# A change to a kernel

A Trainium2 kernel in Tile. Each change is traced through the code before it is run; then its result is given, and at the end why.

## The inputs

From the reference program:

~~~python
D_MODEL = 1024
BATCH = 1
SEQ = 256
DEPTH = 2
GRID_W = 64
CTX_LEN = 256
EPS = 1e-6
N_DIR = 2
D_CONV = D_MODEL // 4
D_MLSTM = D_MODEL // 2
D_LRU = D_MODEL // 4
D_MIX = D_CONV + D_MLSTM + D_LRU
CONV_WIDTH = 31
MLSTM_HEADS = 4
MLSTM_HD = D_MLSTM // MLSTM_HEADS
MLSTM_CHUNK = 128
LRU_HEADS = 4
LRU_BW = D_LRU // LRU_HEADS
LRU_CONV_WIDTH = 4
LRU_C = 8.0
SPLITS = (D_CONV, D_CONV, D_MLSTM, D_MLSTM, D_MLSTM, D_MLSTM,
          N_DIR * MLSTM_HEADS, N_DIR * MLSTM_HEADS, D_LRU, D_LRU)
IN_COLS = sum(SPLITS)
N_GROUPS = 4
EXPERTS_PER_GROUP = 4
N_EXPERTS = N_GROUPS * EXPERTS_PER_GROUP
TOP_K = 2
D_EXPERT = 512
kernel_name = 'hybrid_conv_mlstm_rglru_hmoe_dit'
~~~

The reference program's inputs, by name, type and shape:

~~~text
x: float32 [1, 256, 1024]
c: float32 [1, 1024]
ctx: float32 [1, 256, 1024]
c_ctx: float32 [1024]
w_mod: float32 [2, 1024, 6144]
b_mod: float32 [2, 6144]
norm1_g: float32 [2, 1024]
norm2_g: float32 [2, 1024]
w_in: float32 [2, 1024, 3088]
conv_w: float32 [2, 31, 256]
conv_b: float32 [2, 256]
conv_ln_g: float32 [2, 256]
conv_ln_b: float32 [2, 256]
mlstm_b_i: float32 [2, 2, 4]
mlstm_b_f: float32 [2, 2, 4]
mlstm_norm_g: float32 [2, 512]
lru_conv_w: float32 [2, 2, 4, 256]
lru_conv_b: float32 [2, 2, 256]
lru_w_a: float32 [2, 2, 4, 64, 64]
lru_b_a: float32 [2, 2, 256]
lru_w_x: float32 [2, 2, 4, 64, 64]
lru_b_x: float32 [2, 2, 256]
lru_lambda: float32 [2, 2, 256]
w_out: float32 [2, 1024, 1024]
w_rg: float32 [2, 1024, 4]
b_rg: float32 [2, 4]
w_re: float32 [2, 1024, 16]
b_re: float32 [2, 16]
w_gate: float32 [2, 16, 1024, 512]
w_up: float32 [2, 16, 1024, 512]
w_down: float32 [2, 16, 512, 1024]
final_g: float32 [1024]
~~~

## The kernel

This version passes the check below. Parts that the changes do not touch are left out, as marked.

~~~python
from contextlib import ExitStack
import concourse.bass as bass
import concourse.tile as tile
from concourse import mybir
from concourse._compat import with_exitstack
F32 = mybir.dt.float32
F32R = mybir.dt.float32r
I32 = mybir.dt.int32
AF = mybir.ActivationFunctionType
OP = mybir.AluOpType
AX = mybir.AxisListType
P = 128
D = 1024
KC = 8
NE = 16
EPS = 1e-6
BIG = 1e30
DH = 128
NTAP = 31
C_IDENT, C_MB0, C_MB1, C_TRI0, C_TRI1, C_STRICT, C_IOTA = [128 * i for i in range(7)]
C_MISC = 128 * 7
NCONST = C_MISC + 32
RING = 7
OVER = 3
NPE = 1
BP = (2, 3)
ENGS = [mybir.EngineType.PE, mybir.EngineType.Activation, mybir.EngineType.DVE]
RING2 = (2, 4)
ORDER = [4 * g + j for j in range(4) for g in (0, 2, 1, 3)]
@with_exitstack
def hybrid_kernel(ctx, tc, x, c, cx, c_ctx, w_mod, b_mod, norm1_g, norm2_g, w_in, conv_w, conv_b, conv_ln_g,
# ... lines 32 to 35 left out
    V, S, G, T = nc.vector, nc.scalar, nc.gpsimd, nc.tensor
    keep = ctx.enter_context(tc.tile_pool(name="keep", bufs=1))
    ring = ctx.enter_context(tc.tile_pool(name="ring", bufs=RING))
    dram = ctx.enter_context(tc.tile_pool(name="dram", bufs=1, space=bass.MemoryType.DRAM))
    box = {}
    def show(name, ap):
        if dbg is not None and name in dbg:
            nc.sync.dma_start(dbg[name], ap)
    Yd = dram.tile([NE - NPE, P, D], F32, name="Yd", tag="Yd")
    cnt = [0]
    def bank(shape=(P, 512)):
        cnt[0] += 1
        return box["ps"].tile(list(shape), F32, tag="ps", name=f"ps{cnt[0]}", bufs=box["nps"])
    def kt(shape, dt=F32, name=None, tag=None, bufs=1):
        return keep.tile(list(shape), dt, name=name, tag=tag or name, bufs=bufs)
    blob = kt([P, NCONST], name="blob")
    nc.scalar.dma_start(blob[:, 0:P], consts[:, 0:P])
    ident = blob[:, C_IDENT:C_IDENT + P]
    maskb = [blob[:, C_MB0:C_MB0 + P], blob[:, C_MB1:C_MB1 + P]]
    tri = [blob[:, C_TRI0:C_TRI0 + P], blob[:, C_TRI1:C_TRI1 + P]]
    strict = blob[:, C_STRICT:C_STRICT + P]
    iota1 = blob[:, C_IOTA:C_IOTA + P]
    ebase = blob[:, C_MISC:C_MISC + 16]
    desc4 = blob[:, C_MISC + 16:C_MISC + 20]
    mhalf = blob[:, C_MISC + 20:C_MISC + 24]
    onec = blob[:, C_MISC + 24:C_MISC + 25]
    slotc = [blob[:, C_MISC + 25 + h:C_MISC + 26 + h] for h in range(2)]
    def halves(a):
        return a[0].rearrange("(i p) d -> p i d", p=P)
    def hload(a, name, tag, pool=None):
        t = (pool or keep).tile([P, 2, D], F32, name=name, tag=tag, bufs=1)
        nc.sync.dma_start(t, halves(a))
        return t
    def pair(tag, name, dt=F32):
        return [kt([P, 4, 512], dt, name=f"{name}{h}", tag=f"{tag}{h}") for h in "ab"]
    ones = kt([P, P], name="ones")
    V.memset(ones, 1.0)
    def rows(a, s, **kw):
        return a.rearrange(s, **kw)
    r1 = "l (k p) -> (l k) p"
    r2 = "l d (k p) -> (l d k) p"
    groups = [
        [("c", rows(c, "o (k p) -> (o k) p", p=P)), ("cc", rows(c_ctx, "(k p) -> k p", p=P))],
        [("bm0", rows(b_mod[0], "(k p) -> k p", p=P)), ("n1", rows(norm1_g, r1, p=P)),
         ("n2", rows(norm2_g, r1, p=P)), ("cb", rows(conv_b, r1, p=P)), ("lg", rows(conv_ln_g, r1, p=P)),
         ("lb", rows(conv_ln_b, r1, p=P)), ("lcb", rows(lru_conv_b, r2, p=P))],
        [("bm1", rows(b_mod[1], "(k p) -> k p", p=P)), ("ba", rows(lru_b_a, r2, p=P)),
         ("bx", rows(lru_b_x, r2, p=P)), ("lam", rows(lru_lambda, r2, p=P)),
         ("lcw", rows(lru_conv_w, "l d j (k p) -> (l d j k) p", p=P))],
        [("cw", rows(conv_w, "l j (k p) -> (l j k) p", p=P))],
    ]
    col = {}
    rtall = kt([P, 4, P], name="rtall", tag="uLa")
    rts = []
    for gi, grp in enumerate(groups):
        rt = rtall[:, gi]
        o = 0
        for name, ap in grp:
            n = ap.shape[0]
            nc.scalar.dma_start(rt[o:o + n, :], ap)
            col[name] = (gi, o, n)
            o += n
        rts.append((rt, o))
        if gi == 1:
            nc.scalar.dma_start(blob[:, P:], consts[:, P:])
    def columns(gi):
        rt, o = rts[gi]
        pc = kt([P, o], name=f"pc{gi}")
        ps = bank()
        T.transpose(ps[:, :o], rt[:o, :], ident[:o, :o])
        V.tensor_copy(pc, ps[:, :o])
        for name, _ in groups[gi]:
            _, o0, n = col[name]
            col[name] = pc[:, o0:o0 + n]
    cS = kt([P, KC, 32], name="cS")
    V.memset(cS, 0.0)
    cwh = kt([P, 2 * NTAP * 2], name="cwh")
    halfs = {n: kt([P, w], name=f"h_{n}") for n, w in (("lg", 4), ("lb", 4), ("ba", 8), ("bx", 8))}
    scol = kt([P, 8], name="scol")
    snh = kt([P, 8], name="snh")
    def first_columns():
        columns(0)
        S.activation(cS[:, :, 0], col["c"], AF.Silu)
        S.activation(cS[:, :, 1], col["cc"], AF.Silu)
    def other_columns():
        for gi in (1, 2, 3):
            columns(gi)
        V.tensor_scalar(cwh, col["cw"], 0.5, None, op0=OP.mult)
        for name, t in halfs.items():
            V.tensor_scalar(t, col[name], 0.5, None, op0=OP.mult)
        lam = col["lam"]
        lsp = kt([P, 8], name="lsp")
        lt = kt([P, 8], name="lt")
        V.tensor_scalar(lt, lam, -1.0, 0.0, op0=OP.mult, op1=OP.max)
        V.scalar_tensor_tensor(lsp, lam, -1.0, lam, op0=OP.mult, op1=OP.min)
        S.activation(lsp, lsp, AF.Exp)
        S.activation(lsp, lsp, AF.Ln, bias=onec)
        V.tensor_tensor(lsp, lsp, lt, op=OP.add)
        V.tensor_scalar(scol, lsp, -4.0, None, op0=OP.mult)
        V.tensor_scalar(snh, lsp, 2.0, None, op0=OP.mult)
    bif, brt = [], []
    for l in range(2):
        t = kt([P, 16], name=f"bif{l}")
        nc.scalar.dma_start(t[:, 0:8], mlstm_b_i[l].rearrange("d h -> (d h)").partition_broadcast(P))
        nc.scalar.dma_start(t[:, 8:16], mlstm_b_f[l].rearrange("d h -> (d h)").partition_broadcast(P))
        bif.append(t)
        t = kt([P, 20], name=f"brt{l}")
        nc.scalar.dma_start(t[:, 0:4], b_rg[l].partition_broadcast(P))
        nc.scalar.dma_start(t[:, 4:20], b_re[l].partition_broadcast(P))
        brt.append(t)
    modc = [kt([P, 48, 2], name=f"modc{l}") for l in range(2)]
    s1 = [kt([P, KC, 2], name=f"s1_{l}") for l in range(2)]
    s2 = [kt([P, KC, 2], name=f"s2_{l}") for l in range(2)]
    wn = [0]
    def wtile(src, shape, pool=None):
        wn[0] += 1
        t = (pool or ring).tile(list(shape), F32, tag="w", name=f"w{wn[0]}")
        nc.sync.dma_start(t, src)
        return t
    def split(eng, hi, lo, raw):
        S.copy(hi, raw)
        eng.tensor_tensor(lo, raw, hi.bitcast(F32), op=OP.subtract)
    def wsplit(w, a):
        raw = wcols(w, a)
        wn[0] += 1
        hi, lo = [ring.tile([P, KC, 256], F32R, tag="w", name=f"w{wn[0]}{p}") for p in "hl"]
        for hf in range(2):
            sl = slice(4 * hf, 4 * hf + 4)
            split((V, G)[hf], hi[:, sl], lo[:, sl], raw[:, sl])
        return hi, lo
    def wcols(w, a, n=256):
        return wtile(w[:, a:a + n].rearrange("(k p) f -> p k f", p=P), [P, KC, n])
    def mod_mm(l, q, tmp):
        ps = bank()
        for hf in range(2):
            w = wcols(w_mod[l], q * 512 + hf * 256)
            for k in range(KC):
                j = k % 4
                T.matmul(ps[32 * j:32 * j + 32, hf * 256:hf * 256 + 256], cS[:, k, :], w[:, k, :],
                         start=(k < 4), stop=(k >= 4))
        mp = tmp.tile([P, 512], F32, tag="t2", name=f"mp{l}_{q}")
        S.copy(mp, ps)
        return mp
    def mod_fin(l, q, mp):
        ps2 = bank([P, 4, P])
        for f in range(4):
            T.transpose(ps2[:, f, :], mp[:, f * P:f * P + P], ident)
        mc = modc[l][:, 4 * q:4 * q + 4, :]
        V.tensor_reduce(mc, ps2.rearrange("p f (j m) -> p f m j", m=32)[:, :, 0:2, :], axis=AX.X, op=OP.add)
        b = col[f"bm{l}"][:, 4 * q:4 * q + 4]
        V.tensor_tensor(mc, mc, b.unsqueeze(2).to_broadcast([P, 4, 2]), op=OP.add)
    def mod_pair(l, q, tmp):
        mod_fin(l, q, mod_mm(l, q, tmp))
    def mod_scale(dst, l, ch, g):
        for m in range(2):
            V.scalar_tensor_tensor(dst[l][:, :, m], modc[l][:, 8 * ch:8 * ch + 8, m], 1.0,
                                   col[g][:, 8 * l:8 * l + 8], op0=OP.add, op1=OP.mult)
    def gate_rows(l, ch, pool, tag, ms, bufs=1):
        g = {}
        for m in ms:
            t = pool.tile([P, D], F32, tag=tag, name=f"gr{l}_{ch}_{m}", bufs=bufs)
            for hf in range(2):
                ps = bank()
                for f in range(4):
                    k = 8 * ch + 4 * hf + f
                    T.transpose(ps[:, f * P:f * P + P], modc[l][:, k, m:m + 1].to_broadcast([P, P]), ident)
                S.copy(t[:, hf * 512:hf * 512 + 512], ps)
            g[m] = t
        return g
    def rstd_of(h, ss, junk, sq=None):
        if sq is None:
            for i in range(2):
                S.activation(junk[i], h[:, i, :], AF.Square, accum_out=ss[:, 0, i:i + 1])
        else:
            V.tensor_reduce(ss[:, 0, :], sq, axis=AX.X, op=OP.add)
        V.tensor_scalar(ss[:, 1, :], ss[:, 0, :], 1.0 / D, EPS, op0=OP.mult, op1=OP.add)
        G.tensor_tensor(ss[:, 2, :], ss[:, 1, :], mhalf[:, 0:2], op=OP.pow)
        return ss[:, 2]
    def norm_nat(h, xs, r):
        for i in range(2):
            V.tensor_scalar(xs[i], h[i], r[:, i:i + 1], None, op0=OP.mult)
        return xs
    def norm_T(xs, m, l, sc, ch, dst, lo, c0, perm, tmp):
        for kp in range(4):
            ps = bank([P, 2, 2, P])
            for kk in range(2):
                k = 2 * kp + kk
                for i in range(2):
                    T.transpose(ps[:, kk, i, :], xs[i][:, k * P:k * P + P], ident)
            k2 = slice(2 * (kp % 2), 2 * (kp % 2) + 2)
            d = dst[kp // 2][:, k2, c0:c0 + 256]
            if lo is None:
                raw = d
            else:
                cnt[0] += 1
                raw = tmp.tile([P, 2, 256], F32, "t2", f"un{cnt[0]}")
            for kk in range(2):
                k = 2 * kp + kk
                o = raw[:, kk]
                src = ps[:, kk].rearrange("p i t -> p (i t)")
                if perm:
                    o = o.rearrange("p (w r) -> p r w", r=4)
                    src = src.rearrange("p (r w) -> p r w", r=4)
                if kk == 0:
                    S.activation(o, src, AF.Identity, bias=modc[l][:, 8 * ch + k, m:m + 1],
                                 scale=sc[l][:, k, m:m + 1])
                else:
                    V.tensor_scalar(o, src, sc[l][:, k, m:m + 1], modc[l][:, 8 * ch + k, m:m + 1],
                                    op0=OP.mult, op1=OP.add)
            if lo is not None:
                split(V, d, lo[kp // 2][:, k2, c0:c0 + 256], raw)
    def thin1(w, srcs, nt, tmp, name):
        ps = bank()
        n = nt * P
        for si, src in enumerate(srcs):
            for k in range(KC):
                j = k % 4
                T.matmul(ps[32 * j:32 * j + 32, :n], w[:, k, :], src[k // 4][:, k % 4, :n],
                         start=(si == 0 and k < 4), stop=(si == len(srcs) - 1 and k >= 4))
        sb = tmp.tile([P, 512], F32, tag="t2", name=f"{name}s")
        S.copy(sb[:, :n], ps[:, :n])
        return sb
    def thin2(sb, nt):
        ps2 = bank([P, 4, P])
        for i in range(nt):
            T.transpose(ps2[:, i, :], sb[:, i * P:i * P + P], ident)
        return ps2.rearrange("p i (j m) -> p i m j", m=32)[:, 0:nt]
    def mixer(l, hs, fill):
        last = l == 1
        nseq = 1 if last else 2
        NO = 256 * nseq
        nto = 2 * nseq
        with tc.tile_pool(name=f"mx{l}", bufs=1, reuse_waits="tile") as mx, \
                tc.tile_pool(name=f"mp{l}", bufs=1, space=bass.MemoryType.PSUM, reuse_waits="tile") as mps:
            box["ps"], box["nps"] = mps, 8
            NB = {"t2": 4, "t4": 4, "q4": 6, "sm": 4}
            class tmp:
                @staticmethod
                def tile(shape, dt, tag, name, bufs=None):
                    return mx.tile(list(shape), dt, tag=tag, name=name, bufs=bufs or NB[tag])
            def t4(name, shape):
                return tmp.tile(shape, F32, "t4", f"{name}{l}")
            def q4(name, shape):
                return tmp.tile(shape, F32, "q4", f"{name}{l}")
            def t2(name, shape=(P, 512)):
                return tmp.tile(shape, F32, "t2", f"{name}{l}")
            def sm(name, shape, dt=F32, tag=None):
                return mx.tile(list(shape), dt, name=f"{name}{l}", tag=tag or name)
            def pump(n=1):
                for _ in range(n):
                    late = box.pop("late", None)
                    if fill:
                        box["late"] = fill.pop(0)(tmp)
                    if late:
                        late()
            if l == 0:
                first_columns()
                mp0 = mod_mm(0, 0, tmp)
                hs = [hload(x, "xl", "hl"), hload(cx, "xc", "B", mx)]
                other_columns()
                mod_fin(0, 0, mp0)
                mod_pair(0, 1, tmp)
                xs = []
                for m, h in enumerate(hs):
                    x2 = [t4(f"xs{m}{i}", [P, D]) for i in range(2)]
                    xs.append(norm_nat([h[:, i, :] for i in range(2)], x2, rstd_of(h, sm(f"ss{m}", [P, 3, 2]), x2)))
                mod_pair(0, 2, tmp)
                mod_pair(0, 3, tmp)
                mod_scale(s1, 0, 1, "n1")
                uh = pair("uT", f"uh{l}", F32R)
                ul = pair("uL", f"ul{l}", F32R)
                for m in range(2):
                    norm_T(xs[m], m, l, s1, 0, uh, ul, 256 * m, False, tmp)
            else:
                uh, ul = box["u"]
            def U(u, k):
                return u[k // 4][:, k % 4, :]
            def zT(w, c0, n):
                ps = bank()
                hi, lo = w
                j = 0
                for a, b in ((hi, uh), (lo, uh), (hi, ul)):
                    for k in range(KC):
                        T.matmul(ps[:, :n], a[:, k, c0:c0 + P], U(b, k)[:, :n], start=(j == 0), stop=(j == 3 * KC - 1))
                        j += 1
                return ps
            def znat(ws, i):
                ps = bank()
                for hp, (hi, lo) in enumerate(ws):
                    j = 0
                    for a, b in ((hi, uh), (lo, uh), (hi, ul)):
                        for k in range(KC):
                            T.matmul(ps[:, 256 * hp:256 * hp + 256], U(b, k)[:, i * P:i * P + P], a[:, k, :],
                                     start=(j == 0), stop=(j == 3 * KC - 1))
                            j += 1
                return ps
            w0 = box["w0"] if last else [wsplit(w_in[l], 2576)]
            w16 = sm("w16", [P, KC, 32])
            V.memset(w16, 0.0)
            nc.sync.dma_start(w16[:, :, 0:16], w_in[l, :, 2560:2576].rearrange("(k p) e -> p k e", p=P))
            ngh = sm("ngh", [P, 512])
            nc.sync.dma_start(ngh, mlstm_norm_g[l].partition_broadcast(P))
            bd = sm("bd", [P, 2, 2, 2, P])
            V.memset(bd, 0.0)
            for wi, w in enumerate((lru_w_a, lru_w_x)):
                for e in range(2):
                    for d in range(2):
                        nc.sync.dma_start(bd[64 * e:64 * e + 64, wi, d, :, 64 * e:64 * e + 64],
                                          w[l, d].rearrange("(q e) i o -> e i q o", e=2)[e])
            AB = sm("AB", [P, 4, 64])
# ... lines 346 to 351 left out
            LT = sm("LT", [64, 4])
# ... lines 353 to 358 left out
            G.memset(mp, 0.0)
            gt = {}
            def gates1():
                gt["s"] = thin1(w16, [[t.bitcast(F32) for t in u] for u in (uh, ul)], 4, tmp, f"g{l}")
            def gates2():
                pg = thin2(gt["s"], 4)
                V.tensor_reduce(ig, pg[:, :, 0:16, :], axis=AX.X, op=OP.add)
                V.tensor_tensor(ig, ig, bif[l][:, None, :].to_broadcast([P, 4, 16]), op=OP.add)
                V.tensor_scalar(fm, ig[:, :, 8:16], 0.0, None, op0=OP.min)
                V.scalar_tensor_tensor(fe, ig[:, :, 8:16], -1.0, ig[:, :, 8:16], op0=OP.mult, op1=OP.min)
                S.activation(fe, fe, AF.Exp)
                S.activation(fe, fe, AF.Ln, bias=onec)
                for d in range(2):
                    V.tensor_tensor(Lf[:, :, 32 * d:32 * d + 4], fm[:, :, 4 * d:4 * d + 4],
                                    fe[:, :, 4 * d:4 * d + 4], op=OP.subtract)
            def gates3():
                pb = bank([P, 4, 4, 4])
                for d in range(2):
                    T.matmul(pb[:, d], tri[d], Lf[:, :, 32 * d:32 * d + 4], start=True, stop=True)
                    T.matmul(pb[:, 2 + d], ones, Lf[:, :, 32 * d:32 * d + 4], start=True, stop=True)
                for d in range(2):
                    V.tensor_copy(Bn[:, :, 4 * d:4 * d + 4], pb[:, d])
# ... lines 381 to 387 left out
            def gates4():
                AT = t2("AT", (64, 4, P))
# ... lines 390 to 393 left out
                MT = t2("MT", (64, 4, P))
# ... lines 395 to 406 left out
            def gates5():
                pmn = bank([P, 4, 64])
                for i in range(4):
                    T.transpose(pmn[:, i, :], gt["MT"][:, i, :], ident[:64, :64])
                for d in range(2):
                    V.tensor_copy(Mn[:, :, 4 * d:4 * d + 4], pmn[:, :, 32 * d:32 * d + 4])
                V.tensor_tensor(emt, Mn, Bn, op=OP.add)
                S.activation(emt, emt, AF.Exp, scale=-1.0)
            lr = {}
            def lru_taps(ch):
                lr[ch] = xc, th, aa, ti = [q4(f"lr{j}{ch}", [P, 2, 512]) for j in range(4)]
                for d in range(2):
                    ix = (l * 2 + d) * 2 + ch
                    xo = xc[:, d, :].rearrange("p (s t) -> p s t", s=2)
                    for j in range(4):
                        jj = ((l * 2 + d) * 4 + j) * 2 + ch
                        wcol = col["lcw"][:, jj:jj + 1]
                        s0 = j if d == 0 else 6 - j
                        src = xp[:, ch, :, s0:s0 + 256]
                        if j == 0:
                            V.tensor_scalar(xo, src, wcol, col["lcb"][:, ix:ix + 1], op0=OP.mult, op1=OP.add)
                        else:
                            V.scalar_tensor_tensor(xo, src, wcol, xo, op0=OP.mult, op1=OP.add)
# ... lines 430 to 462 left out
            else:
                qT = kt([P, 4, 512], name=f"qT{l}", tag="hl")
            kT = sm("kT", [P, 4, 512], tag="B")
            def z_x(wx):
                gates1()
                for ch in range(2):
                    ps = zT(wx, ch * P, 512)
                    S.copy(xp[:, ch, :, 3:259], ps.rearrange("p (s t) -> p s t", s=2))
                    (gates2, gates3)[ch]()
                    lru_taps(ch)
            def z_conv(wv, wg, between):
                for ch in range(2):
                    pg = zT(wg, ch * P, NO)
                    tg = t2(f"tg{ch}")
                    S.activation(tg[:, :NO], pg[:, :NO], AF.Tanh, scale=0.5)
                    between[2 * ch]()
                    pv = zT(wv, ch * P, NO)
                    V.scalar_tensor_tensor(cb[:, ch, :, 15:271], tg[:, :NO].rearrange("p (s t) -> p s t", t=256), 1.0,
                                           pv[:, :NO].rearrange("p (s t) -> p s t", t=256), op0=OP.add, op1=OP.mult)
                    between[2 * ch + 1]()
            def z_qk(off, dst, n, scl, between):
                for hp in range(2):
                    w = wsplit(w_in[l], off + 256 * hp)
                    for hh in range(2):
                        ps = zT(w, hh * P, n)
                        S.activation(dst[:, 2 * hp + hh, :n], ps[:, :n], AF.Copy, scale=scl)
                        between[2 * hp + hh]()
                    pump()
            def none():
                pass
# ... lines 493 to 518 left out
            def st_tile(i):
                pS = bank([P, 4, P])
                for hd in range(4):
                    T.matmul(pS[:, hd, :], kT[:, hd, i * P:i * P + P], qT[:, hd, i * P:i * P + P],
                             start=True, stop=True)
                STs[i] = tmp.tile([P, 4, P], F32, "st", f"st{l}_{i}", 2)
                S.copy(STs[i], pS)
# ... lines 526 to 532 left out
            def chunk_a(n):
# ... lines 534 to 536 left out
                for d in range(2):
# ... lines 538 to 543 left out
                    nx = tmp.tile([P, 16], F32, "nx", f"nx{l}_{n}_{d}", 6)
# ... lines 545 to 561 left out
                    if outp:
                        X = X2_[:, d]
# ... lines 564 to 575 left out
            def chunk_b(n):
                for d in range(2):
                    i, outp, nx, kw, X, qs = ch_[n, d]
                    Cd = Cs[d]
                    if outp:
                        dn = tmp.tile([P, 8], F32, "dn", f"dn{l}_{n}_{d}", 4)
# ... lines 582 to 622 left out
            def v_tile(i):
                ps = znat(wvs, i)
                S.copy(va[:, i, :, 0:P], ps.rearrange("p (h e) -> p h e", h=4))
# ... lines 626 to 645 left out
            def ln_in():
                for i in range(nto):
                    ps = bank([P, 2, P])
                    for ch in range(2):
                        T.transpose(ps[:, ch, :], acc[:, ch].rearrange("p s t -> p (s t)")[:, i * P:i * P + P], ident)
                    flat = ps.rearrange("p c e -> p (c e)")
                    V.bn_stats(bst[:, i, :], flat)
                    V.bn_aggr(bag[:, i, 0:2], bst[:, i, :])
                    V.tensor_scalar(bag[:, i, 2:3], bag[:, i, 1:2], EPS, None, op0=OP.add)
                    G.tensor_tensor(bag[:, i, 3:4], bag[:, i, 2:3], mhalf[:, 0:1], op=OP.pow)
                    V.tensor_scalar(xnat[:, i, :], flat, bag[:, i, 0:1], bag[:, i, 3:4], op0=OP.subtract, op1=OP.mult)
            def unperm(t, *src):
                if last:
                    return (t.rearrange("p (r w) -> p w r", r=4),
                            *(a.rearrange("p (w r) -> p w r", r=4) for a in src))
                return (t, *src)
# ... lines 662 to 697 left out
            def o_tile(i):
                ps = znat(wos, i)
                ogs[i] = og = t2(f"og{i}")
                S.activation(og, ps, AF.Tanh, scale=0.5)
                V.scalar_tensor_tensor(og, og, 1.0, ngh, op0=OP.add, op1=OP.mult)
            def fin_a(i):
                mst = tmp.tile([P, 4, 6], F32, "mst", f"mst{l}_{i}", 2)
                mag = tmp.tile([P, 4, 4], F32, "mag", f"mag{l}_{i}", 2)
# ... lines 706 to 715 left out
            def fin_b(i):
                ps = bank([P, 4, P])
                for hd in range(4):
                    T.transpose(ps[:, hd, :], hacc[:, i, hd * P:hd * P + P], ident)
                if last:
                    hi, lo = (m.rearrange("p h (r w) -> p h w r", r=4)[:, :, 32 * i:32 * i + 32, :]
                              for m in (mixM[0], mixM[1]))
                    src = ps.rearrange("p h (w r) -> p h w r", r=4)
                    for hd in range(4):
                        split(V, hi[:, hd], lo[:, hd], src[:, hd])
                else:
                    split(V, mixM[0][:, i], mixM[1][:, i], ps)
# ... lines 728 to 751 left out
            def MX(p, k, i):
                if 2 <= k < 6:
                    return mixM[p][:, k - 2, i * P:i * P + P] if last else mixM[p][:, i, k - 2, :]
                return (mixOh, mixOl)[p][:, k % 4, i * P:i * P + P]
# ... lines 756 to 787 left out
    def moe(l, hs, fill):
        last = l == 1
        NT = 2 if last else 4
        NTOK = NT * P
        with tc.tile_pool(name=f"mo{l}", bufs=1, reuse_waits="tile") as mo, \
                tc.tile_pool(name=f"op{l}", bufs=1, space=bass.MemoryType.PSUM, reuse_waits="tile") as ops:
            box["ps"], box["nps"] = ops, 4 if last else 6
            NB = {"t2": 3, "t4": 2, "gr": NT // 2, "sm": 4, "t8": 2, "Y": 2 if last else 3, "Yp": 2}
            yp = "Yp" if last else "t4"
            pec = range(0 if last else NE - NPE, NE)
            def mt(name, shape, dt=F32, tag=None, bufs=1):
                return mo.tile(list(shape), dt, name=f"{name}{l}", tag=tag or name, bufs=bufs)
            class tmp:
                @staticmethod
                def tile(shape, dt, tag, name, bufs=None):
                    return mo.tile(list(shape), dt, tag=tag, name=name, bufs=bufs or NB[tag])
# ... lines 804 to 807 left out
            def ewt(src, shape):
                wn[0] += 1
                ne[0] += 1
                kind = slots[ne[0] % len(slots)]
                if kind == "r":
                    t = ring.tile(list(shape), F32, tag="w", name=f"w{wn[0]}")
                elif kind == "m":
                    t = mo.tile(list(shape), F32, tag="w2", name=f"w{wn[0]}", bufs=RING2[l])
                else:
                    t = kt(shape, name=f"w{wn[0]}", tag=kind)
                nc.sync.dma_start(t, src)
                return t
            def pump(n=1):
                for _ in range(n):
                    late = box.pop("late", None)
                    if fill:
                        box["late"] = fill.pop(0)(tmp)
                    if late:
                        late()
            if not last:
                vh = mt("vh", [P, NT, D], F32R)
            def flush():
                if "late" in box:
                    box.pop("late")()
# ... lines 832 to 845 left out
            def bc(t, n=4):
                return t.unsqueeze(2).to_broadcast([P, NT, n])
            m4 = [mt(f"m4_{j}", [P, NT, 4]) for j in range(6)]
            m1 = [mt(f"m1_{j}", [P, NT]) for j in range(8)]
            def first_max(src, oh, mx_):
                V.tensor_reduce(mx_, src, axis=AX.X, op=OP.max)
                V.tensor_tensor(oh, src, bc(mx_), op=OP.is_ge)
                V.tensor_tensor(oh, oh, d4, op=OP.mult)
                V.tensor_reduce(m1[7], oh, axis=AX.X, op=OP.max)
                V.tensor_tensor(oh, oh, bc(m1[7]), op=OP.is_equal)
# ... lines 856 to 868 left out
            def spread(A, oh):
                V.tensor_tensor(A, ohg.unsqueeze(3).to_broadcast([P, NT, 4, 4]),
                                oh[:, :, None, :].to_broadcast([P, NT, 4, 4]), op=OP.mult)
            V.tensor_tensor(el, oh1, oh2, op=OP.add)
            spread(AA, el)
            AA = AA.rearrange("p i g j -> p i (g j)")
# ... lines 875 to 879 left out
            def onehot(pr):
                P2 = tmp.tile([P, NT, 256], F32R, "t4", f"P2_{l}_{pr}")
                for j in range(2):
                    e = ORDER[2 * pr + j]
                    for i in range(NT):
                        V.tensor_scalar(P2[:, i, j * P:j * P + P], iota1, pm1[:, i, e:e + 1], None, op0=OP.is_equal)
                XT = tmp.tile([P, KC, 256], F32, "t8", f"XT{l}_{pr}")
                st[pr] = XT, P2
# ... lines 888 to 978 left out
            X2 = ops.tile([P, 512], F32, name=f"X2_{l}", tag="X2")
            Y2 = ops.tile([P, 512], F32, name=f"Y2_{l}", tag="Y2")
# ... lines 981 to 983 left out
            if last:
                X1 = ops.tile([P, 512], F32, name="X1", tag="X1")
                Z.append(ops.tile([P, 512], F32, name="Y3", tag="Y3"))
# ... lines 987 to 989 left out
            def ahead(done, less=0):
                while len(wt) < min(6 * NE, 6 * done + len(slots) - less):
                    x, j = divmod(len(wt), 6)
                    e = ORDER[x]
                    if j < 4:
                        w, hf = (w_gate, w_up)[j % 2], j // 2
                        src = w[l, e, 512 * hf:512 * hf + 512, :].rearrange("(k p) f -> p k f", p=P)
                        wt.append(ewt(src, [P, 4, 512]))
                    else:
                        hf = j - 4
                        src = w_down[l, e, 256 * hf:256 * hf + 256, :].rearrange("(k p) f -> p k f", p=P)
                        wt.append(ewt(src, [P, 2, D]))
            def load_w(x):
                g0, u0, g1, u1, d0, d1 = wt[6 * x:6 * x + 6]
                return [g0, g1, u0, u1, d0, d1]
            def gu(x, b, ps, ws):
                XT = st[x // 2][0]
                w, q = (64, 512) if b is None else (32, 256)
                c0 = (x % 2) * P + 32 * (b or 0)
                o0 = 256 * ((b or 0) % 2)
                for k in range(KC):
                    for t in range(P // w):
                        g, f0 = (t, 0) if b is None else (t // 2, 256 * (t % 2))
                        T.matmul(ps[w * t:w * t + w, o0:o0 + q], XT[:, k, c0:c0 + w],
                                 ws[2 * g + k // 4][:, k % 4, f0:f0 + q], start=(k == 0), stop=(k == KC - 1))
            def evac(x, b, ps):
                gs = tmp.tile([P, 512], F32, "t2", f"gs{l}_{x}_{b}")
                if x in pec:
                    V.tensor_tensor(gs.rearrange("p (b f) -> p b f", b=2), ps.rearrange("p (b f) -> p b f", b=2),
                                    Wc[:, x, 2 * b:2 * b + 2].unsqueeze(2).to_broadcast([P, 2, 256]), op=OP.mult)
                else:
                    S.copy(gs, ps)
                return gs
            def act(x, b, gs):
# ... lines 1024 to 1026 left out
                sg = tmp.tile([P, 4, 64], F32, "sg", f"sg{l}_{x}_{b}", 2)
                hT = tmp.tile([P, 4, 64], F32, "hT", f"hT{l}_{x}_{b}", 3)
# ... lines 1029 to 1038 left out
            def down(b, hT, ps, ws):
                w, q = (64, 512) if b == 0 else (32, 256)
                o0 = 256 if b == 2 else 0
                for k in range(4):
                    if b == 0:
                        hk = hT[:, k, :]
                    else:
                        hk = hT[:, 2 * (b - 1) + k % 2, 32 * (k // 2):32 * (k // 2) + 32]
                    for t in range(P // w):
                        T.matmul(ps[w * t:w * t + w, o0:o0 + q], hk, ws[4 + k // 2][:, k % 2, q * t:q * t + q],
                                 start=(k == 0), stop=(k == 3))
            pt_ = {}
            pend = []
            def prep(x):
# ... lines 1053 to 1064 left out
                if last:
                    PT = tmp.tile([P, 2, NT * P], F32R, "PT", f"PT{l}_{x}", 2)
                else:
                    if x == pec[0]:
                        box["PT"] = tmp.tile([P, 2, 2, NT * P], F32R, "t8", f"PT{l}")
                    PT = box["PT"][:, x - pec[0]]
# ... lines 1071 to 1074 left out
            def down_w(b, hT, ws):
                for k in range(4):
                    for h in range(2):
                        r0 = 64 * (h ^ b)
                        T.matmul(Z[h][r0:r0 + 64, :], hT[:, k, :], ws[4 + k // 2][:, k % 2, 512 * h:512 * h + 512],
                                 start=(k == 0), stop=(k == 3))
            def spread_y(x, ms):
                ys = {}
                for m in ms:
                    whole = x == NE - 1
                    if whole:
                        t2 = tmp.tile([P, 2, 512], F32, yp, f"yt{l}_{x}_{m}")
                    for h in range(2):
# ... lines 1088 to 1091 left out
                        t = tmp.tile([P, 512], F32, "Y", f"yt{l}_{x}_{m}{h}")
                        y2 = tmp.tile([P, 2, 512], F32R, yp, f"y2{l}_{x}_{m}{h}")
# ... lines 1094 to 1097 left out
            def totals():
                return [yas[i][:, 0] if yas and i < taken[0] else hs[i // 2][:, i % 2] for i in range(NT)]
            def to_tokens(x, ys, src, dst=None):
                dst = dst or src
                ts = [2 * m + ii for m in range(NT // 2) if (m, 0) in ys for ii in range(2)]
                for i in ts:
                    for h in range(2):
                        ps = bank()
                        pt = pt_[x][:, h, i * P:i * P + P]
                        for j, y in enumerate(ys[i // 2, h]):
                            T.matmul(ps, pt if len(ys[i // 2, h]) == 2 else pt.bitcast(F32), y, start=(j == 0),
                                     stop=(j == len(ys[i // 2, h]) - 1))
                        sl = slice(512 * h, 512 * h + 512)
                        V.tensor_tensor(dst[i][:, sl], src[i][:, sl], ps, op=OP.add)
            def store(x, b, ps, n_s):
                Y = tmp.tile([P, 512], F32, "Y", f"Y{l}_{x}_{b}")
                if b == 0:
                    S.copy(Y, ps)
                    nc.scalar.dma_start(Yd[x, 0:64, :].rearrange("s (h f) -> h s f", f=512), Y)
                else:
                    V.tensor_copy(Y, ps)
                    for c in range(2):
                        s0 = 64 + 32 * c
                        nc.scalar.dma_start(Yd[x, s0:s0 + 32, :].rearrange("s (h f) -> h s f", f=256),
                                            Y[:, 256 * c:256 * c + 256], cond=(n_s > s0))
            def overflow():
                n_any = nc.values_load(cnti[0:1, NE:NE + 1], min_val=0, max_val=NTOK)
                with tc.If(n_any > P):
                    cw = mt("cw", [P, NT, NE + 1])
                    cw2 = mt("cw2", [P, NT, NE])
                    fh = tmp.tile([P, 2, 512], F32, yp, f"fh{l}")
                    V.memset(cw, 0.0)
                    V.scalar_tensor_tensor(cw[:, :, 0:NE], pm1, float(P) + 0.5, Wt, op0=OP.is_gt, op1=OP.mult)
                    with tc.For_i(0, NE, 1) as ei:
                        def lw(w, k, c0):
                            wn[0] += 1
                            t = tmp.tile([P, 512], F32, "Y", f"w{wn[0]}")
                            nc.scalar.dma_start(t, w[l][bass.ds(ei, 1), k * P:k * P + P, c0:c0 + 512]
                                                .rearrange("o p f -> p (o f)"))
                            return t
                        for m in range(NT // 2):
                            for w in (w_gate, w_up):
                                pw = [bank(), bank()]
                                for k in range(KC):
                                    wk = lw(w, k, 0)
                                    vn = tmp.tile([P, 2, P], F32, "sg", f"vn{m}{k}", 2)
# ... lines 1144 to 1150 left out
                                    vk = tmp.tile([P, 2, P], F32, "hT", f"vk{m}{k}", 3)
# ... lines 1152 to 1160 left out
                            for i in range(2):
# ... lines 1162 to 1165 left out
                                ht = tmp.tile([P, 512], F32, "t2", f"ft{m}{i}")
                                V.tensor_copy(ht, pt)
                                hts.append(ht)
                            for hf in range(2):
# ... lines 1170 to 1175 left out
                                for i in range(2):
                                    hh = hs[m][:, i, sl]
                                    yt = tmp.tile([P, 512], F32, "t2", f"fy{m}{hf}{i}")
# ... lines 1179 to 1183 left out
            def fetch():
                Yf = Yd.rearrange("e s d -> (e s) d")
                for i in range(NT):
                    if i % 2 == 0:
                        ya = mt(f"ya{i}", [P, 2, 2, D], tag=("vh", "vl")[i // 2])
                    yas.append(ya[:, i % 2])
                    for cc in range(2):
                        G.indirect_dma_start(out=yas[i][:, cc, :], out_offset=None, in_=Yf,
                                             in_offset=bass.IndirectOffsetOnAxis(ap=rowi[:, cc, i:i + 1], axis=0),
                                             bounds_check=(NE - NPE) * P - 1, oob_is_err=False)
            def gate(ts):
                ps = bank()
                T.matmul(ps[:, 0:2 * NT], ident, wsel.rearrange("p c i -> p (c i)"), start=True, stop=True)
                ws2 = mt(f"ws2{ts[0]}", [P, 2, NT])
                V.tensor_copy(ws2, ps[:, 0:2 * NT].rearrange("p (c i) -> p c i", c=2))
                return ts, ws2
            def take(ts, ws2):
                taken[0] += len(ts)
                for i in ts:
                    h, y = hs[i // 2][:, i % 2, :], yas[i]
                    S.activation(y[:, 0, :], y[:, 0, :], AF.Copy, scale=ws2[:, 0, i:i + 1])
                    for hf in range(2):
                        sl = slice(512 * hf, 512 * hf + 512)
                        V.scalar_tensor_tensor(y[:, 0, sl], y[:, 1, sl], ws2[:, 1, i:i + 1], y[:, 0, sl],
                                               op0=OP.mult, op1=OP.add)
                        V.tensor_tensor(y[:, 0, sl], y[:, 0, sl], gr[i // 2][:, sl], op=OP.mult)
                        G.tensor_tensor(y[:, 0, sl], h[:, sl], y[:, 0, sl], op=OP.add)
            def count(x):
                e = ORDER[x]
                return T.value_load(cnti[0:1, e:e + 1], min_val=0, max_val=NTOK)
            n_next = count(0)
            ahead(0)
            for x in range(NE):
                e = ORDER[x]
                ws = load_w(x)
                if last and x == NE - 2:
                    fin = tmp.tile([P, 2, D], F32, "t8", "fin")
# ... lines 1221 to 1322 left out
            if last:
                ys = spread_y(NE - 1, (0,))
                xn = tmp.tile([P, 2, D], F32, "t8", "xn")
                ss = [tmp.tile([P, 4], F32, "sm", f"fs{i}") for i in range(2)]
# ... lines 1327 to 1344 left out
    def mod_late(l, q, tmp):
        mp = mod_mm(l, q, tmp)
        def fin():
            mod_fin(l, q, mp)
            if (l, q) == (1, 3):
                mod_scale(s1, 1, 1, "n1")
        return fin
    mods = [[(lambda tmp, l=l, q=q: mod_late(l, q, tmp)) for q in range(12)] for l in range(2)]
    with tc.manual_schedule(engines={mybir.EngineType.PE}):
        hs = mixer(0, None, mods[0][4:])
        hs = moe(0, hs, mods[1][:4 + len(BP)])
        hs = mixer(1, hs, mods[1][4 + len(BP):])
        moe(1, hs, [])
_INS = ['x', 'c', 'ctx', 'c_ctx', 'w_mod', 'b_mod', 'norm1_g', 'norm2_g', 'w_in', 'conv_w', 'conv_b', 'conv_ln_g',
# ... lines 1359 to 1361 left out
_OUTS = [((1, 256, 1024), 'float32')]
# ... lines 1363 to 1382 left out
def kernel(**inputs):
# ... lines 1384 to 1390 left out
    for name in _INS + ['consts']:
        a = _constants() if name == 'consts' else _np.ascontiguousarray(inputs[name])
        arrays[f"in_{name}_dram"] = a
        args.append(nc.dram_tensor(f"in_{name}_dram", a.shape, _mybir.dt.from_np(a.dtype), kind="ExternalInput").ap())
    for i, (shape, dtype) in enumerate(_OUTS):
        dt = _mybir.dt.from_np(_np.dtype(dtype))
        args.append(nc.dram_tensor(f"out_{i}_dram", shape, dt, kind="ExternalOutput").ap())
# ... lines 1398 to 1403 left out
~~~

## The check

Each version is built for the chip and then run in the instruction-level simulator with its race detector on. The run must end, and the outputs must be finite and agree with the reference within bounds. A version can fail by a data race, a semaphore race, a deadlock, NaN or inf, wrong values, a read of memory that it has not written, or a refusal by the build. The simulator fills memory that was never written with NaN and refuses most reads of bytes that still belong to an earlier tile. Tile gives a tile its slot at its first write; tiles of one tag take their slots in the order in which the code first writes them, while other ready work may be reordered; a deadlock over slots is found when the kernel is built.

## Change 1, to the kernel above

~~~diff
--- before.py
+++ after.py
@@ -57,8 +57,8 @@
     iota1 = blob[:, C_IOTA:C_IOTA + P]
     ebase = blob[:, C_MISC:C_MISC + 16]
     desc4 = blob[:, C_MISC + 16:C_MISC + 20]
-    mhalf = blob[:, C_MISC + 20:C_MISC + 24]
-    onec = blob[:, C_MISC + 24:C_MISC + 25]
+    mhalf = kt([P, 4], name="mhalf")
+    V.memset(mhalf, -0.5)
     slotc = [blob[:, C_MISC + 25 + h:C_MISC + 26 + h] for h in range(2)]
     def halves(a):
         return a[0].rearrange("(i p) d -> p i d", p=P)
@@ -70,6 +70,7 @@
         return [kt([P, 4, 512], dt, name=f"{name}{h}", tag=f"{tag}{h}") for h in "ab"]
     ones = kt([P, P], name="ones")
     V.memset(ones, 1.0)
+    onec = ones[:, 0:1]
     def rows(a, s, **kw):
         return a.rearrange(s, **kw)
     r1 = "l (k p) -> (l k) p"
@@ -85,19 +86,16 @@
         [("cw", rows(conv_w, "l j (k p) -> (l j k) p", p=P))],
     ]
     col = {}
-    rtall = kt([P, 4, P], name="rtall", tag="uLa")
     rts = []
-    for gi, grp in enumerate(groups):
-        rt = rtall[:, gi]
+    def load_rows(gi, eng):
+        rt = box["rows"][:, gi]
         o = 0
-        for name, ap in grp:
+        for name, ap in groups[gi]:
             n = ap.shape[0]
-            nc.scalar.dma_start(rt[o:o + n, :], ap)
+            eng.dma_start(rt[o:o + n, :], ap)
             col[name] = (gi, o, n)
             o += n
         rts.append((rt, o))
-        if gi == 1:
-            nc.scalar.dma_start(blob[:, P:], consts[:, P:])
     def columns(gi):
         rt, o = rts[gi]
         pc = kt([P, o], name=f"pc{gi}")
@@ -118,7 +116,7 @@
         S.activation(cS[:, :, 0], col["c"], AF.Silu)
         S.activation(cS[:, :, 1], col["cc"], AF.Silu)
     def other_columns():
-        for gi in (1, 2, 3):
+        for gi in (2, 3):
             columns(gi)
         V.tensor_scalar(cwh, col["cw"], 0.5, None, op0=OP.mult)
         for name, t in halfs.items():
@@ -134,15 +132,16 @@
         V.tensor_scalar(scol, lsp, -4.0, None, op0=OP.mult)
         V.tensor_scalar(snh, lsp, 2.0, None, op0=OP.mult)
     bif, brt = [], []
-    for l in range(2):
-        t = kt([P, 16], name=f"bif{l}")
-        nc.scalar.dma_start(t[:, 0:8], mlstm_b_i[l].rearrange("d h -> (d h)").partition_broadcast(P))
-        nc.scalar.dma_start(t[:, 8:16], mlstm_b_f[l].rearrange("d h -> (d h)").partition_broadcast(P))
-        bif.append(t)
-        t = kt([P, 20], name=f"brt{l}")
-        nc.scalar.dma_start(t[:, 0:4], b_rg[l].partition_broadcast(P))
-        nc.scalar.dma_start(t[:, 4:20], b_re[l].partition_broadcast(P))
-        brt.append(t)
+    def load_biases():
+        for l in range(2):
+            t = kt([P, 16], name=f"bif{l}")
+            nc.sync.dma_start(t[:, 0:8], mlstm_b_i[l].rearrange("d h -> (d h)").partition_broadcast(P))
+            nc.sync.dma_start(t[:, 8:16], mlstm_b_f[l].rearrange("d h -> (d h)").partition_broadcast(P))
+            bif.append(t)
+            t = kt([P, 20], name=f"brt{l}")
+            nc.sync.dma_start(t[:, 0:4], b_rg[l].partition_broadcast(P))
+            nc.sync.dma_start(t[:, 4:20], b_re[l].partition_broadcast(P))
+            brt.append(t)
     modc = [kt([P, 48, 2], name=f"modc{l}") for l in range(2)]
     s1 = [kt([P, KC, 2], name=f"s1_{l}") for l in range(2)]
     s2 = [kt([P, KC, 2], name=f"s2_{l}") for l in range(2)]
@@ -186,10 +185,10 @@
         V.tensor_tensor(mc, mc, b.unsqueeze(2).to_broadcast([P, 4, 2]), op=OP.add)
     def mod_pair(l, q, tmp):
         mod_fin(l, q, mod_mm(l, q, tmp))
-    def mod_scale(dst, l, ch, g):
+    def mod_scale(dst, l, ch, g, a=0, b=KC):
         for m in range(2):
-            V.scalar_tensor_tensor(dst[l][:, :, m], modc[l][:, 8 * ch:8 * ch + 8, m], 1.0,
-                                   col[g][:, 8 * l:8 * l + 8], op0=OP.add, op1=OP.mult)
+            V.scalar_tensor_tensor(dst[l][:, a:b, m], modc[l][:, 8 * ch + a:8 * ch + b, m], 1.0,
+                                   col[g][:, 8 * l + a:8 * l + b], op0=OP.add, op1=OP.mult)
     def gate_rows(l, ch, pool, tag, ms, bufs=1):
         g = {}
         for m in ms:
@@ -215,13 +214,16 @@
         for i in range(2):
             V.tensor_scalar(xs[i], h[i], r[:, i:i + 1], None, op0=OP.mult)
         return xs
-    def norm_T(xs, m, l, sc, ch, dst, lo, c0, perm, tmp):
-        for kp in range(4):
-            ps = bank([P, 2, 2, P])
-            for kk in range(2):
-                k = 2 * kp + kk
-                for i in range(2):
-                    T.transpose(ps[:, kk, i, :], xs[i][:, k * P:k * P + P], ident)
+    def norm_t(xs, kp):
+        ps = bank([P, 2, 2, P])
+        for kk in range(2):
+            k = 2 * kp + kk
+            for i in range(2):
+                T.transpose(ps[:, kk, i, :], xs[i][:, k * P:k * P + P], ident)
+        return ps
+    def norm_T(xs, m, l, sc, ch, dst, lo, c0, perm, tmp, pss=None):
+        for kp in pss or range(4):
+            ps = pss[kp] if pss else norm_t(xs, kp)
             k2 = slice(2 * (kp % 2), 2 * (kp % 2) + 2)
             d = dst[kp // 2][:, k2, c0:c0 + 256]
             if lo is None:
@@ -244,14 +246,17 @@
                                     op0=OP.mult, op1=OP.add)
             if lo is not None:
                 split(V, d, lo[kp // 2][:, k2, c0:c0 + 256], raw)
-    def thin1(w, srcs, nt, tmp, name):
-        ps = bank()
-        n = nt * P
+    def thin0(ps, w, srcs, n, ks):
         for si, src in enumerate(srcs):
-            for k in range(KC):
+            for k in ks:
                 j = k % 4
                 T.matmul(ps[32 * j:32 * j + 32, :n], w[:, k, :], src[k // 4][:, k % 4, :n],
                          start=(si == 0 and k < 4), stop=(si == len(srcs) - 1 and k >= 4))
+    def thin1(w, srcs, nt, tmp, name, ps=None):
+        n = nt * P
+        if ps is None:
+            ps = bank()
+            thin0(ps, w, srcs, n, range(KC))
         sb = tmp.tile([P, 512], F32, tag="t2", name=f"{name}s")
         S.copy(sb[:, :n], ps[:, :n])
         return sb
@@ -289,35 +294,48 @@
                     if late:
                         late()
             if l == 0:
+                box["rows"] = sm("rows", [P, 4, P], tag="D")
+                load_rows(0, nc.scalar)
+                warm = sm("warm", [P, 1])
+                S.activation(warm, onec, AF.Silu)
+                hl = hload(x, "xl", "hl")
                 first_columns()
-                mp0 = mod_mm(0, 0, tmp)
-                hs = [hload(x, "xl", "hl"), hload(cx, "xc", "B", mx)]
-                other_columns()
-                mod_fin(0, 0, mp0)
-                mod_pair(0, 1, tmp)
-                xs = []
-                for m, h in enumerate(hs):
+                uh = pair("uT", f"uh{l}", F32R)
+                ul = pair("uL", f"ul{l}", F32R)
+                xs, pss = [], []
+                def into(m, h):
                     x2 = [t4(f"xs{m}{i}", [P, D]) for i in range(2)]
                     xs.append(norm_nat([h[:, i, :] for i in range(2)], x2, rstd_of(h, sm(f"ss{m}", [P, 3, 2]), x2)))
-                mod_pair(0, 2, tmp)
-                mod_pair(0, 3, tmp)
-                mod_scale(s1, 0, 1, "n1")
-                uh = pair("uT", f"uh{l}", F32R)
-                ul = pair("uL", f"ul{l}", F32R)
-                for m in range(2):
-                    norm_T(xs[m], m, l, s1, 0, uh, ul, 256 * m, False, tmp)
+                def turn(kps):
+                    pss[:] = [{kp: norm_t(xs[m], kp) for kp in kps} for m in range(2)]
+                def ev():
+                    for m in range(2):
+                        norm_T(xs[m], m, l, s1, 0, uh, ul, 256 * m, False, tmp, pss[m])
+                mp0 = mod_mm(0, 0, tmp)
+                load_rows(1, nc.sync)
+                hc = hload(cx, "xc", "B", mx)
+                columns(1)
+                into(0, hl)
+                mod_fin(0, 0, mp0)
+                mp2 = mod_mm(0, 2, tmp)
+                nc.sync.dma_start(blob[:, P:], consts[:, P:])
+                into(1, hc)
+                turn((0, 1))
+                mod_fin(0, 2, mp2)
+                mod_scale(s1, 0, 1, "n1", 0, 4)
+                ev()
             else:
                 uh, ul = box["u"]
             def U(u, k):
                 return u[k // 4][:, k % 4, :]
-            def zT(w, c0, n):
-                ps = bank()
+            def zT(w, c0, n, ps=None, ks=range(KC)):
+                if ps is None:
+                    ps = bank()
                 hi, lo = w
-                j = 0
-                for a, b in ((hi, uh), (lo, uh), (hi, ul)):
-                    for k in range(KC):
-                        T.matmul(ps[:, :n], a[:, k, c0:c0 + P], U(b, k)[:, :n], start=(j == 0), stop=(j == 3 * KC - 1))
-                        j += 1
+                for j, (a, b) in enumerate(((hi, uh), (lo, uh), (hi, ul))):
+                    for k in ks:
+                        T.matmul(ps[:, :n], a[:, k, c0:c0 + P], U(b, k)[:, :n], start=(j == 0 and k == 0),
+                                 stop=(j == 2 and k == KC - 1))
                 return ps
             def znat(ws, i):
                 ps = bank()
@@ -329,10 +347,33 @@
                                      start=(j == 0), stop=(j == 3 * KC - 1))
                             j += 1
                 return ps
-            w0 = box["w0"] if last else [wsplit(w_in[l], 2576)]
             w16 = sm("w16", [P, KC, 32])
             V.memset(w16, 0.0)
             nc.sync.dma_start(w16[:, :, 0:16], w_in[l, :, 2560:2576].rearrange("(k p) e -> p k e", p=P))
+            w0 = box["w0"] if last else [wsplit(w_in[l], 2576)]
+            u32 = [[t.bitcast(F32) for t in u] for u in (uh, ul)]
+            gps, zps = None, [None] * 2
+            if l == 0:
+                half = range(4)
+                gps, zps = bank(), [bank() for _ in range(2)]
+                thin0(gps, w16, u32, 512, half)
+                mp1 = mod_mm(0, 1, tmp)
+                zT(w0[0], 0, 512, zps[0], half)
+                zT(w0[0], P, 512, zps[1], half)
+                mod_fin(0, 1, mp1)
+                mp3 = mod_mm(0, 3, tmp)
+                turn((2, 3))
+                mod_fin(0, 3, mp3)
+                mod_scale(s1, 0, 1, "n1", 4, KC)
+                ev()
+                for gi in (2, 3):
+                    load_rows(gi, nc.sync)
+                load_biases()
+                half = range(4, KC)
+                thin0(gps, w16, u32, 512, half)
+                other_columns()
+                for ch in range(2):
+                    zT(w0[0], ch * P, 512, zps[ch], half)
             ngh = sm("ngh", [P, 512])
             nc.sync.dma_start(ngh, mlstm_norm_g[l].partition_broadcast(P))
             bd = sm("bd", [P, 2, 2, 2, P])
@@ -359,7 +400,7 @@
             G.memset(mp, 0.0)
             gt = {}
             def gates1():
-                gt["s"] = thin1(w16, [[t.bitcast(F32) for t in u] for u in (uh, ul)], 4, tmp, f"g{l}")
+                gt["s"] = thin1(w16, u32, 4, tmp, f"g{l}", gps)
             def gates2():
                 pg = thin2(gt["s"], 4)
                 V.tensor_reduce(ig, pg[:, :, 0:16, :], axis=AX.X, op=OP.add)
@@ -466,7 +507,7 @@
             def z_x(wx):
                 gates1()
                 for ch in range(2):
-                    ps = zT(wx, ch * P, 512)
+                    ps = zps[ch] or zT(wx, ch * P, 512)
                     S.copy(xp[:, ch, :, 3:259], ps.rearrange("p (s t) -> p s t", s=2))
                     (gates2, gates3)[ch]()
                     lru_taps(ch)
~~~

### Trace

1. Hunks, in order.
- `mhalf` becomes a `[P, 4]` keep tile memset to -0.5; `onec` becomes `ones[:, 0:1]`.
- `rtall` (tag `uLa`) goes. `load_rows(gi, eng)` fills `box["rows"][:, gi]`; the load of `blob[:, P:]` leaves this loop.
- `other_columns` covers groups 2 and 3 only.
- `load_biases` wraps the `bif`/`brt` loads, on the sync queue.
- `mod_scale` gets a range `a:b`; `norm_t` is cut out of `norm_T`, which may take ready banks in `pss`; `thin0` is cut out of `thin1`.
- The layer-0 prologue is rewritten: tile `rows` (pool `mx`, tag `D`), `warm`, `hl`, `hc`, `into`, `turn`, `ev`.
- `zT` takes `ps` and `ks`; `w16` loads before `w0`; a layer-0 block holds `gps`, `zps[0]`, `zps[1]` across two K halves; `gates1` and `z_x` consume them.

2. Are the new constants legal and written? `V.memset(mhalf, -0.5)` stands after `kt` and `V`. `G.tensor_tensor(..., mhalf[:, 0:2], op=OP.pow)` reads SBUF only, and a reciprocal square root needs -0.5. `V.memset(ones, 1.0)` precedes `onec = ones[:, 0:1]`, and the uses as `bias=onec` keep the `[P, 1]` shape. `_constants` is left out, but the formula fixes both values.

3. Who reads `blob[:, P:]` before `nc.sync.dma_start(blob[:, P:], consts[:, P:])`? The prologue ahead of that line uses `ident` (columns 0 to 127, still loaded early on the scalar queue), `onec` and `mhalf`. `tri` is first read in `gates3`, later in the code, and Tile orders a later read behind the DMA. This closes.

4. Are the rows and `col` filled before use? `rts` is appended for 0, 1, 2, 3 in call order, so `rts[gi]` matches. Group 0 has 8+8=16 rows; group 1 has 48+16+16+4+4+4+8=100; group 2 has 48+8+8+8+32=104; group 3 has 124. Each transpose reads `rt[:o]`, exactly what was loaded. `columns(0)` follows `load_rows(0, nc.scalar)`. `columns(1)` follows `load_rows(1, nc.sync)` and precedes `mod_fin(0, 0, mp0)`, which needs `bm0`. `n1` is in group 1, before both `mod_scale` calls. `lam`, `cw`, `ba`, `bx` are in groups 2 and 3, loaded before `other_columns`.

5. Could tag `D` hurt? `rows` is the first tile written under it on the printed lines, and its last reader is the transpose in `columns(3)`. A later tile of that tag only waits for this. The other holders of `D` are not printed, so a space total cannot be formed.

6. Do the modulation halves line up? First pass: `mod_fin` q=0 writes `modc` 0..3 (shift) and q=2 writes 8..11; `mod_scale(..., 0, 4)` reads `modc[8:12]` and writes `s1[0:4]`. `turn((0, 1))` covers k=0..3, and `ev` reads `s1[k]` and `modc[k]` for exactly those. Second pass: q=1 writes 4..7, q=3 writes 12..15, `mod_scale(..., 4, KC)` reads 12:16, `turn((2, 3))` covers k=4..7. `for kp in pss or range(4)` iterates the dict keys. `pss[:] =` changes the list in place, so `ev` sees the new banks.

7. Do the PSUM groups survive the split? For `gps`, the first half has si=0, k=0..3 with `start` true, one per quadrant 32j; si=1, k=0..3 adds. The second half, k=4..7, has `start` false throughout, and `stop` comes at si=1. A PSUM page of the Trainium skill says a `first_mm` clears the bits of the whole bank on the quadrants written: each `start` in `gps` touches its own quadrant only, and the intervening matmuls and transposes write other tiles, in other banks. For `zT`, `start` is true at j=0, k=0 only, in the first half; the second half runs j=0..2 over k=4..7, and `stop` falls at j=2, k=7. All 24 products are added once.

8. Do eight banks suffice, with PE in program order? In the first pass, four banks from `turn((0, 1))` plus one in `mod_fin(0, 2)` make five; `mod_mm(0, 2)`'s bank goes back after its `S.copy`. In the second pass, `gps`, `zps[0]`, `zps[1]` are held, `turn((2, 3))` takes four: seven. `mod_fin(0, 3)` takes the eighth. It needs the banks of `mod_mm(0, 1)`, `mod_fin(0, 1)` and `mod_mm(0, 3)` back: each has a copy or reduce depending on no later PE work. Then `ev` frees four before `other_columns` asks for two.
First writes run `gps`, `mod_mm(0, 1)`, `zps[0]`, `zps[1]`. A strictly rotating allotment would make the ninth tile wait on `gps`, but slots come from a free pool, so this fits exactly.

9. Tag `t2`, four slots: the order is `mp0`, `mp2`, four `un`, `mp1`, `mp3`, four `un`, then the gates tile. The third `un` needs `mp0`, released by transposes that precede `mod_mm(0, 2)` on PE; the fourth needs `mp2`, released by `mod_fin(0, 2)` before `ev`. `mp1` and `mp3` wait on splits that need no later PE work. No cycle.

10. Tag `w`, seven slots: two for q=0, two for q=2, raw, hi, lo make seven. The two of q=1 need the first two slots, read out by `mod_mm(0, 0)` earlier on PE. The two of q=3 likewise come after q=2. hi and lo stay held, leaving five. Tag `t4`: four `xs` tiles in four slots, held until `turn((2, 3))`; no other `t4` tile is written in between.

11. Is every half of `uh`, `ul` written before a read? The first `thin0` and `zT` use k=0..3, index `u[0]`, columns 0..511; `ev` wrote `dst[0]` for `c0`=0 and 256. k=4..7 reads `u[1]` after the second `ev`. `u32` is only a view. `uLa` no longer has an earlier tile.

12. Does anything miss `hs`, now still None in layer 0? `hc` sits in tag `B`, which `kT` takes over, so the old `hs[1]` could not be read after that either; `w_o` is partly left out. In layer 1, `gps` is None and `zps` is `[None] * 2`, so `thin1` and `zT` take their old paths. `zps[ch] or zT(...)` tests a tile object's truth; a plain object is true.

13. Other added work: `warm` is written and never read, its input `onec` is written. `bif` and `brt` fill in `load_biases`, ahead of `gates2`. `w16` is memset before its DMA and before `thin0`.

14. Weighing: no fault was found. The riskiest new access is the eighth bank, requested by `mod_fin(0, 3)` while `gps`, both `zps` and four `turn` banks are held; `S.copy(mp, ps)` in `mod_mm` returns the bank that closes it. What remains is unprinted: tag `D`, and any reader of `hs`. The forecast is a pass.

Verdict before the run: it passes the check (chance of passing: 84 in 100).

### Result

The version passed the check.

## Why change 1 passed

A near version deadlocked:

~~~text
DeadlockException: Deadlock detected!
Tile wr1_8630 (needed by I-8631, InstMemset from kernel.py::555) is waiting for a slot of tag 'wr' of pool 'keep' (bufs=1); all of that tag's slots are held by wr0_1180.
Tile cb0_490 (needed by I-491, InstMemset from kernel.py::495) is waiting for a slot of tag 't4' of pool 'mx0' (bufs=4); all of that tag's slots are held by xs000_146, xs010_147, xs100_186, xs110_187.
Tile ul0a_108 (needed by I-228, InstTensorTensor from kernel.py::158) is waiting for a slot of tag 'uLa' of pool 'keep' (bufs=1); all of that tag's slots are held by rtall_70.
[cut]
~~~

From that version to this one:

~~~diff
--- before.py
+++ after.py
@@ -87,8 +87,7 @@
     ]
     col = {}
-    rtall = kt([P, 4, P], name="rtall", tag="uLa")
     rts = []
     def load_rows(gi, eng):
-        rt = rtall[:, gi]
+        rt = box["rows"][:, gi]
         o = 0
         for name, ap in groups[gi]:
@@ -98,5 +97,4 @@
             o += n
         rts.append((rt, o))
-    load_rows(0, nc.scalar)
     def columns(gi):
         rt, o = rts[gi]
@@ -297,4 +295,6 @@
                         late()
             if l == 0:
+                box["rows"] = sm("rows", [P, 4, P], tag="D")
+                load_rows(0, nc.scalar)
                 warm = sm("warm", [P, 1])
                 S.activation(warm, onec, AF.Silu)
~~~

The place that could most easily have broken is the slot of tag `uLa`, which the split prologue needs early. `ev()` first writes `ul0a` in the first pass, while group 2 and 3 rows are loaded only later by `load_rows(gi, nc.sync)` and read last by `columns(3)`, inside `other_columns()`. PE follows code order (`tc.manual_schedule`), and before that transpose stands `thin0(gps, w16, u32, 512, half)`, which reads the first half of `uh` and `ul`.

If the rows shared `uLa`, `ul0a` would wait for `columns(3)`, and `columns(3)` for PE work that needs `ul0a`. The near version did that: "Tile ul0a_108 ... is waiting for a slot of tag 'uLa' ... held by rtall_70". The `t4` line (`cb0_490`, held by four `xs` tiles) is likely downstream, since `turn((2, 3))` lies behind the blocked matmuls.

`box["rows"] = sm("rows", [P, 4, P], tag="D")` keeps the rows in another pool and tag, so `ul` waits for none of them. The old kernel could share `uLa` because `columns(1)` to `columns(3)` ran in `other_columns()` before `norm_T` first wrote `ul`. The rule, that a tile waits while all the slots of its tag are held, is the message's. The deadlock was found in the build, so nothing would reach a chip.

The trace in hindsight. The forecast was right. Step 11 holds the deciding fact, "`uLa` no longer has an earlier tile", but only as a closing remark: it does not trace that rows left there would be held until `columns(3)`, behind matmuls that read `ul`. Step 14 ranks the eighth bank as riskiest instead; the printed lines of the near version's message, which is cut, name no bank. The row counts 16, 100, 104 and 124, the bank count of eight and the `t2` order recount correctly. Step 5 and step 12 rested on lines left out, the other tiles of tag `D` and readers of `hs`; the pass settles both for the simulator.

To carry over. When a prologue is reordered so that a staging tile is read later, check which tile shares its tag and whether the staging tile's last reader now stands, in PE's code order, behind work that needs that other tile.
